# A change to a kernel

A Trainium2 kernel in raw Bass. Each change is traced through the code before it is run; then its result is given, and at the end why.

## The inputs

From the reference program:

~~~python
D_MODEL = 1024
BATCH = 1
SEQ = 512
DEPTH = 1
D_CONV = D_MODEL
CONV_K = 3
HEAD_DIM = 64
N_HEADS = D_MODEL // HEAD_DIM
N_KV_HEADS = 4
GROUP = N_HEADS // N_KV_HEADS
D_ATTN = N_HEADS * HEAD_DIM
D_KV = N_KV_HEADS * HEAD_DIM
WINDOW = 128
BLOCK = 128
ROPE_THETA = 10000.0
D_FF = 2816
N_MOD = 9
EPS = 1e-6
ADA_INIT = 0.5
NEG_INF = -1e30
IN_SPLITS = [D_CONV, D_CONV, D_CONV, D_ATTN, D_KV, D_KV, D_MODEL, D_MODEL]
IN_OFFSETS = [int(o) for o in np.cumsum(IN_SPLITS)[:-1]]
D_IN = int(sum(IN_SPLITS))
MEM_LEN = 256
MIX_WIDTH = D_MODEL
HGRN_WIDTH = MIX_WIDTH // 2
MLSTM_WIDTH = MIX_WIDTH - HGRN_WIDTH
HGRN_HEADS = 4
HGRN_HEAD_DIM = HGRN_WIDTH // HGRN_HEADS
MLSTM_HEADS = 4
MLSTM_HEAD_DIM = MLSTM_WIDTH // MLSTM_HEADS
CONV_WIDTH = 5
XATTN_HEADS = 4
XATTN_HEAD_DIM = D_MODEL // XATTN_HEADS
D_FF_2 = 4 * D_MODEL
CHUNK = 64
NORM_EPS = 1e-6
MLSTM_FGATE_BIAS = 3.0
D_IN_2 = 5 * HGRN_WIDTH + 4 * MLSTM_WIDTH + 4 * MLSTM_HEADS
_drawn_inputs = setup_inputs
def setup_inputs(seed=0):
    out = dict(first_inputs(seed))
    for name, value in second_inputs(seed + 1).items():
        if name != "x":
            out[name + "_2"] = value
    return out
def setup_inputs(seed=0):
    import zlib
    import numpy as np
    out = dict(_drawn_inputs(seed))
    spreads = {}
    factors = {'g_ffn1': 5.853,
     'sinks': 8.0,
     'g_ffn2': 6.203,
     'norm_xattn_2': 8.0,
     'norm_mem_2': 7.83,
     'hgrn_norm_2': 2.776,
     'mlstm_conv_b_2': 8.0,
     'mlstm_norm_2': 3.161,
     'norm_mlp_2': 6.451}
    for name, (base, spread) in spreads.items():
        noise = np.random.default_rng([zlib.crc32(name.encode()), seed]).standard_normal(out[name].shape)
        drawn = base * np.exp(spread * noise) if base else spread * noise
        out[name] = __import__('jax').numpy.asarray(drawn.astype(out[name].dtype))
    for name, factor in factors.items():
        out[name] = (out[name] * factor).astype(out[name].dtype)
    return out
~~~

## The kernel

This version passes the check below. Parts that the changes do not touch are left out, as marked.

~~~python
import math
from contextlib import ExitStack
import numpy as np
import concourse.bass as bass
from concourse import mybir
ALU = mybir.AluOpType
ACT = mybir.ActivationFunctionType
AX_X = mybir.AxisListType.X
F32 = mybir.dt.float32
F32R = mybir.dt.float32r
U8 = mybir.dt.uint8
P = 128
S = 512
D = 1024
DC = D // P
NB = S // P
# ... lines 17 to 23 left out
N_Q = 16
MEM = 256
NH2 = 4
# ... lines 27 to 33 stand in the diff
MLSTM_LOG_SCALE = -0.5 * math.log(P)
BIG = 1e30
V_FFN_LEN = 2 * (FF // P) + len(FF_PARTS) * DC
# ... lines 37 to 46 left out
V_HG = V_GATE + 1
V_ML = V_HG + 5 * NH2
V_WO2 = V_ML + 4 * NH2
# ... lines 50 to 55 left out
ADA_PART = (16, 36, 56, 72)
# ... lines 57 to 78 left out
def columns(*names):
    at, where = 0, {}
# ... lines 81 to 87 left out
CON, N_CON = columns(("ident", P), ("ones", P), ("rot", P), ("tri", 2 * P), ("win", 2 * P), ("sel", 8 * P))
SUM, NEG_MAX, SINK, DEN, RDEN, ROW_MAX = range(6)
def build(nc, x_in, mem_in, vec_in, con_in, rope_in, mask_in, w8_in, w6_in, out):
    with ExitStack() as ctx:
        def sb(name, shape, dt=F32):
            return ctx.enter_context(nc.sbuf_tensor(name, shape, dt))
        def sem(name):
            return ctx.enter_context(nc.semaphore(name))
        bank = [ctx.enter_context(nc.psum_tensor(f"bank{i}", [P, S], F32)) for i in range(8)]
# ... lines 97 to 113 left out
        eps_col = sb("eps_col", [P, 1])
# ... lines 115 to 122 left out
        square = [sb(f"square{i}", [P, S]) for i in range(2)]
        square_sum = sb("square_sum", [P, S])
        rstd = sb("rstd", [P, S])
        normed = [sb(f"normed{i}", [P, S]) for i in range(2)]
        gate_in = [sb(f"gate_in{i}", [P, S]) for i in range(2)]
        opnd = [sb(f"opnd{i}", [P, S]) for i in range(2)]
        WORK = 16100
        work = sb("work", [P, WORK])
        at = [0]
        def place(*shape):
            n = int(np.prod(shape))
            assert at[0] + n <= WORK, (at, n)
            a = work[:, at[0]:at[0] + n]
            at[0] += n
            return a.rearrange("p (a b) -> p a b", b=shape[1]) if len(shape) == 2 else a
# ... lines 138 to 146 left out
        probT = place(2, S)
        rope_a, rope_b = prob[0], prob[1]
        mask_f32 = qT[:, 0:4, :].rearrange("p a b -> p (a b)")[:, 0:2 * LEVELS * P]
        mask_f32 = mask_f32.rearrange("p (a b) -> p a b", b=P)
        at[0] = 0
        hg = [{n: place(S) for n in ("q", "f0", "k0", "f1", "k1", "g", "v")} for _ in range(2)]
# ... lines 153 to 160 stand in the diff
        neg_m = place(2, S)
        ml_dm = place(2, S)
        ml_qk = [(place(S), place(S)), None]
        at[0] = 7 * S
# ... lines 165 to 175 stand in the diff
        at[0] = 2 * LEVELS * P
        mem_rstd = place(MEM)
        at[0] = 4 * S
        xk = place(DC, MEM)
        xv = place(2, D)
        xq = place(DC, S)
        x_prob = [place(4, 2 * P) for _ in range(2)]
        x_probT = place(2, S)
        at[0] = 25 * S
# ... lines 185 to 188 left out
        ident = con[:, CON["ident"]:CON["ident"] + P]
        ones = con[:, CON["ones"]:CON["ones"] + P]
# ... lines 191 to 193 left out
        def vcol(name, i=0, rows=P):
            return vec[0:rows, VEC[name] + i:VEC[name] + i + 1]
# ... lines 196 to 220 left out
        op_src, op_hi, op_ready = sem("op_src"), sem("op_hi"), sem("op_ready")
        rot_done, rope_mul, rope_done = sem("rot_done"), sem("rope_mul"), sem("rope_done")
        vT_done, vtok_done = sem("vT_done"), sem("vtok_done")
# ... lines 224 to 229 left out
        gate_chain, acol_done = sem("gate_chain"), sem("acol_done")
        sig_done, fk_done = sem("sig_done"), sem("fk_done")
        lev_done, lev_taken, decay, sc_taken = sem("lev_done"), sem("lev_taken"), sem("decay"), sem("sc_taken")
# ... lines 233 to 241 stand in the diff
        out_v, stored = sem("out_v"), sem("stored")
        block = ctx.enter_context(nc.Block())
        def x_ready(eng, n, c):
# ... lines 245 to 261 left out
        def view(first, *dims):
            return bass.AP(first.tensor, first.offset, [first.ap[0], *dims])
# ... lines 264 to 277 left out
        def unit_groups():
            for h in range(NH2):
                yield h, range(V_HG + 5 * (h + 1), V_HG + 5 * (h + 2)) if h + 1 < NH2 else range(V_ML, V_ML + 5)
        def unit_dst(v):
            if v < V_ML:
                h, k = divmod(v - V_HG, 5)
                s = hg[h % 2]
                return (s["q"], s["f0"], s["f1"], gate_in[0][:], s["g"])[k]
# ... lines 286 to 291 stand in the diff
            return view(t[:, (S // 2, 2 * S)[dr]:(S // 2, 2 * S)[dr] + 1], [S, 2], [1, S // 2])
        @block.sync
        def _(sp):
# ... lines 295 to 350 left out
        def _(pool):
            n_con = CON["sel"]
            pool.dma_start(memT, mem_in).then_inc(mem_landed, 16)
            pool.dma_start(con[:, 0:n_con], con_in[:, 0:n_con]).then_inc(con_landed, 16)
            pool.wait_ge(sq_done, 1)
# ... lines 356 to 379 stand in the diff
                for c in range(1, DC - 1):
                    pool.wait_ge(sq_done, DC * n + c + 1)
                    if c > 1:
                        pool.wait_ge(sq_added, (DC - 2) * n + c - 1)
                    nc.gpsimd.tensor_tensor(square_sum[:, 0:w], square_sum[:, 0:w], square[c % 2][:, 0:w],
                                            ALU.add).then_inc(sq_added, 1)
                    if n == N_FINAL:
# ... lines 387 to 389 left out
                        nc.gpsimd.tensor_tensor(fsq_sum, fsq_sum, fsq[c % 2], ALU.add).then_inc(fsq_added, 1)
# ... lines 391 to 410 left out
        def _(act):
            nxt = [0]
            def split(v, dv=0, u=None, du=0):
# ... lines 414 to 418 left out
                nc.scalar.activation(whi[v % 2][:, 0:kc * P], raw[u % 4][:, 0:kc * P], ACT.Copy).then_inc(w_hi, 1)
            def split_next(v):
                if nxt[0] <= v + 1 < V_END:
                    split(v + 1)
                    nxt[0] = v + 2
# ... lines 424 to 448 left out
            def scaled_hi(n, c):
                x_ready(act, n, c)
                scale = fin_mix[:, 0, c:c + 1] if n == N_FINAL else gain_col(n, c)
                nc.scalar.activation(h_out(n, c)[0], norm_src(n, c), ACT.Identity, bias=zero_col[:, 0:1],
                                     scale=scale).then_inc(h_hi, 1)
# ... lines 454 to 552 left out
            def step_exp(i, S_, n_keys_lo, sink):
                act.wait_ge(neg_max, i + 1)
                for hh in range(4):
                    ins = nc.scalar.activation(S_[i % 2][:, hh, n_keys_lo:], S_[i % 2][:, hh, n_keys_lo:], ACT.Exp,
                                               bias=stat[:, i % 2, NEG_MAX, hh:hh + 1],
                                               accum_out=stat[:, i % 2, SUM, hh:hh + 1])
# ... lines 559 to 613 left out
            for c in range(DC):
                act.wait_ge(gated, DC)
                act.wait_ge(unit_done, V_WO)
                nc.scalar.activation(hhi[:, c, :], merged[:, c, :], ACT.Copy).then_inc(op_hi, 1)
# ... lines 618 to 628 left out
            nc.scalar.activation(rstd[:], bank[4][:], ACT.Ln, bias=eps2_col[:, 0:1], scale=1.0 / D).then_inc(fr_ln, 1)
            act.wait_ge(sum_done, N_FINAL + 1)
            nc.scalar.activation(square_sum[:], bank[5][:], ACT.Ln, bias=eps_col[:, 0:1],
                                 scale=1.0 / D).then_inc(rstd_ln, 1)
            act.wait_ge(fr_ln, 1)
            nc.scalar.activation(rstd[:], rstd[:], ACT.Exp, scale=-0.5).then_inc(fr_done, 1)
            act.wait_ge(rstd_ln, N_FINAL + 1)
            nc.scalar.activation(square_sum[:], square_sum[:], ACT.Exp, scale=-0.5).then_inc(rstd_done, 1)
# ... lines 637 to 640 left out
            nc.scalar.activation(row["z"][0:8, :], row["z"][0:8, :], ACT.Identity,
                                 bias=vcol("b_gate", 1, 8)).then_inc(gate_chain, 1)
            nc.scalar.activation(row["ig"][0:8, :], row["ig"][0:8, :], ACT.Identity,
                                 bias=vcol("b_gate", 0, 8)).then_inc(gate_chain, 1)
            act.wait_ge(gate_chain, 1)
            nc.scalar.activation(row["t"][0:8, :], row["z"][0:8, :], ACT.Abs).then_inc(gate_chain, 1)
            act.wait_ge(gate_chain, 3)
            nc.scalar.activation(row["t"][0:8, :], row["t"][0:8, :], ACT.Exp, scale=-1.0).then_inc(gate_chain, 1)
            act.wait_ge(gate_chain, 4)
            nc.scalar.activation(row["t"][0:8, :], row["t"][0:8, :], ACT.Ln, bias=1.0).then_inc(gate_chain, 1)
            def group_values(v):
                if V_HG <= v < V_ML and (v - V_HG) % 5 == 3:
                    h = (v - V_HG) // 5
                    act.wait_ge(vT_done, 2 + h + 1)
                    nc.scalar.activation(hg[h % 2]["v"], bank[5][:], ACT.Copy).then_inc(vtok_done, 1)
                elif v >= V_ML and (v - V_ML) % 4 == 2:
# ... lines 657 to 664 stand in the diff
                    s = hg[h % 2]
                    col = (0, 4, 8, 12, 16)[k] + h
                    act.wait_ge(evac[v % 2], v // 2 + 1)
                    if k in (1, 2):
                        f, kk, bnd = s[f"f{k - 1}"], s[f"k{k - 1}"], 4 * (k - 1) + h
                        nc.scalar.activation(kk, f, ACT.Sigmoid, bias=neg_b_in[:, col:col + 1],
                                             scale=-1.0).then_inc(sig_done, 1)
                        nc.scalar.activation(f, f, ACT.Sigmoid, bias=b_in(col)).then_inc(sig_done, 1)
                        act.wait_ge(sig_done, 4 * h + 2 * k - 1)
                        nc.scalar.activation(kk, kk, ACT.Identity, bias=zero_col[:, 0:1],
                                             scale=lbs[:, 1, bnd:bnd + 1]).then_inc(fk_done, 1)
                        act.wait_ge(sig_done, 4 * h + 2 * k)
                        nc.scalar.activation(f, f, ACT.Identity, bias=lbs[:, 0, bnd:bnd + 1],
                                             scale=lbs[:, 1, bnd:bnd + 1]).then_inc(unit_in, 1)
                    else:
                        dst, func = unit_dst(v), ACT.Identity if k == 3 else ACT.Silu
                        nc.scalar.activation(dst, dst, func, bias=b_in(col)).then_inc(unit_in, 1)
                else:
# ... lines 683 to 686 left out
                    nc.scalar.activation(dst, dst, func, bias=b_in(col)).then_inc(unit_in, 1)
            def after_unit(v):
                split_next(v + 1)
                group_unit(v)
            def silu_qk(h, k):
# ... lines 692 to 708 stand in the diff
                        d = at_ + b * P - t0
                        ins = nc.scalar.activation(sT[h % 2][:, d:d + P], ml_dm[:, dr, b * P:(b + 1) * P], ACT.Exp, bias=bias)
                        lo, hi = ((b + 1) * P, S) if dr == 0 else (0, b * P)
                        if lo < hi:
# ... lines 713 to 718 stand in the diff
                act.wait_ge(hsum_done, h + 1)
                nc.scalar.activation(square[1][:], bank[4][:], ACT.Ln, bias=eps_col[:, 0:1],
                                     scale=1.0 / P).then_inc(hln_done, 1)
                act.wait_ge(hln_done, h + 1)
                nc.scalar.activation(square[1][:], square[1][:], ACT.Exp, scale=-0.5).then_inc(hrs_done, 1)
            def head_hi(h):
                act.wait_ge(op_src, h + 1)
                nc.scalar.activation(ghi[:, h, :], opnd[h % 2][:], ACT.Copy).then_inc(op_hi, 1)
            def take_scores(h, z, dst):
# ... lines 728 to 731 left out
                nc.scalar.activation(dst, src, ACT.Copy).then_inc(sc_taken, 1)
# ... lines 733 to 736 left out
            for h, units in unit_groups():
                for sl, v in enumerate(units):
                    split_next(v)
                    group_values(v - 1)
                    if sl == 0 and h > 0:
                        act.wait_ge(o2_done, h)
                        head_square(bank[6][:])
                        head_rstd(h - 1)
# ... lines 745 to 753 stand in the diff
                        take_scores(h, ITEMS - 3, neighbours(scT))
                        take_scores(h, ITEMS - 2, halves(scT, 0))
# ... lines 756 to 762 left out
            act.wait_ge(o2_done, NH2)
            head_square(bank[6][:])
            decays(0)
            head_rstd(NH2 - 1)
# ... lines 767 to 812 stand in the diff
                if c > 0:
                    scaled_hi(N_XATTN, c - 1)
# ... lines 815 to 817 left out
            for c in range(DC + 4):
# ... lines 819 to 827 left out
                if c >= 5 and c % 2 == 1:
                    act.wait_ge(pv_out, 16 + (c - 5) // 2 + 1)
                    for e in range(2):
                        nc.scalar.activation(ghi[:, c - 5 + e, :], xq[:, c - 5 + e, :], ACT.Copy).then_inc(op_hi, 1)
# ... lines 832 to 838 left out
            def mlp(i, last):
                for c in range(DC):
# ... lines 841 to 846 left out
                    nc.scalar.activation(opnd[c % 2][:], gate_in[c % 2][:], ACT.Square).then_inc(op_src, 1)
                    act.wait_ge(op_src, 8 + c + 1 + DC * i)
                    nc.scalar.activation(ghi[:, c, :], opnd[c % 2][:], ACT.Copy).then_inc(op_hi, 1)
# ... lines 850 to 864 left out
        def _(dve):
# ... lines 866 to 872 left out
            def split_next(v):
                if nxt[0] <= v + 1 < V_END:
                    split(v + 1)
                    nxt[0] = v + 2
            def stt(out_ap, in0, scalar, in1, op0, op1):
                return nc.vector.scalar_tensor_tensor(out=out_ap, in0=in0, scalar=scalar, in1=in1, op0=op0, op1=op1)
# ... lines 879 to 897 left out
            def scaled_lo(n, c):
                scale = fin_mix[:, 0, c:c + 1] if n == N_FINAL else gain_col(n, c)
# ... lines 900 to 1134 left out
            def softmax_last(i, S_, lo, sink):
                p = i % 2
                dve.wait_ge(exp_done, i + 1)
                den = stat[:, p, SUM, :]
                if sink:
                    nc.vector.tensor_tensor(stat[:, p, DEN, :], den, stat[:, p, SINK, :], ALU.add).then_inc(den_done, 1)
                    dve.wait_ge(den_done, i + 1)
                    den = stat[:, p, DEN, :]
# ... lines 1143 to 1178 left out
            def gate_unit(v, base):
                c, k = divmod(v - base, 2)
                split_next(v)
                if k == 1:
# ... lines 1183 to 1187 left out
                    else:
# ... lines 1189 to 1191 left out
                        nc.vector.tensor_tensor(merged[:, c, :], merged[:, c, :], conv_out, ALU.add).then_inc(gated, 1)
# ... lines 1193 to 1220 left out
            def unit_evac(v):
                dve.wait_ge(unit_done, v + 1)
                if v < V_ML and (v - V_HG) % 5 == 3 and v > V_HG + 5:
                    dve.wait_ge(vT_done, 2 + (v - V_HG) // 5)
                if v >= V_ML and (v - V_ML) % 4 == 2:
                    dve.wait_ge(vT_done, 2 + NH2 + (v - V_ML) // 4)
                nc.vector.tensor_tensor(unit_dst(v), bank[v % 2][:], rstd[:], ALU.mult).then_inc(evac[v % 2], 1)
            def x_final(c):
                dve.wait_ge(rstd_done, N_FINAL + 1)
                stt(xT[:, c, :], xT[:, c, :], gain_col(N_FINAL, c), square_sum[:], ALU.mult,
                    ALU.mult).then_inc(normed_done, 1)
            scaled_lo(N_FINAL, DC - 1)
            split_next(V_GATE)
# ... lines 1234 to 1240 stand in the diff
            dve.wait_ge(fr_done, 1)
            nc.vector.tensor_tensor(R["z"], bank[2][0:8, :], rstd[0:8, :], ALU.mult)
            nc.vector.tensor_tensor(R["ig"], bank[V_GATE % 2][0:8, :], rstd[0:8, :], ALU.mult).then_inc(evac[V_GATE % 2], 1)
            split_next(V_HG)
            dve.wait_ge(gate_chain, 5)
            chain = [5]
            def link(ins):
                chain[0] += 1
                ins.then_inc(gate_chain, 1)
                dve.wait_ge(gate_chain, chain[0])
# ... lines 1251 to 1253 left out
            for dr in range(2):
                rev = (lambda t: t) if dr == 0 else (lambda t: t[:, ::-1])
                a_row = R["a"] if dr == 0 else R["z"]
                if dr == 1:
                    split_next(V_HG + 2)
                    unit_evac(V_HG + 1)
                link(nc.vector.tensor_tensor_scan(rev(R[f"cum{dr}"]), rev(R["lf"]), rev(R["lf"]), 0.0, ALU.add, ALU.bypass))
# ... lines 1261 to 1267 stand in the diff
                dve.wait_ge(hnorm_t, h + 1)
                nc.vector.tensor_tensor(opnd[h % 2][:], normed[0][:], gate, ALU.mult).then_inc(op_src, 1)
            def hg_out(h):
                dve.wait_ge(unit_in, 5 * h + 5)
                dve.wait_ge(o2_done, h + 1)
# ... lines 1273 to 1279 stand in the diff
                if m < LEVELS:
                    for dr, f in enumerate((f0, f1)):
                        fp = f.rearrange("p (j a) -> p j a", a=2)
                        nc.vector.tensor_tensor(fsrc(s, dr, m + 1).unsqueeze(2), fp[:, :, 0:1], fp[:, :, 1:2], ALU.mult)
# ... lines 1284 to 1289 left out
            def hg_item(h, z):
# ... lines 1291 to 1293 left out
                if z == 0:
                    if h > 0:
                        dve.wait_ge(o2_done, h)
# ... lines 1297 to 1312 left out
            nc.vector.tensor_scalar(acol[:].rearrange("p a b c -> p (a b c)"), bank[3][:, 0:64], MLSTM_LOG_SCALE, None,
                                    ALU.add).then_inc(acol_done, 1)
            def tap(h, k, j):
                src, w = ml[h % 2]["qk"[k]][:, j:j + S], vcol("mconv_w", DC * j + 4 * k + h)
                dst = ml_qk[h % 2][k]
                if j == 0:
                    dve.wait_ge(unit_in, 5 * NH2 + 4 * h + k + 1)
                    if h >= 2:
                        dve.wait_ge(pair_done, NB * (h - 1))
# ... lines 1322 to 1326 left out
            def taps(h, first, last):
                for i in range(first, last):
                    tap(h, *divmod(i, 5))
            def masked_rows(h):
                dve.wait_ge(neg_m_in, 16 * (h + 1))
                if h > 0:
                    dve.wait_ge(s_exp, NB * h)
                for dr in range(2):
                    nc.vector.tensor_tensor(ml_dm[:, dr, :].rearrange("p (b t) -> p b t", t=P),
                                            neg_m[:, dr, :].rearrange("p (b t) -> p b t", t=P),
                                            tri[:, dr, :].unsqueeze(1).to_broadcast([P, NB, P]), ALU.add).then_inc(dm_done, 1)
            def decayed(h, b):
                dve.wait_ge(s_exp, NB * h + b + 1)
                dve.wait_ge(pair_done, NB * h + b + 1)
                for dr in range(2):
                    t0, t1, at_ = s_range(dr, b)
# ... lines 1343 to 1360 stand in the diff
            for h, units in unit_groups():
                s = hg[h % 2]
                for sl, v in enumerate(units):
                    if sl == 0:
                        dve.wait_ge(fk_done, 2 * h + 2)
                        dve.wait_ge(unit_in, 5 * h + 3)
                        nc.vector.tensor_tensor(normed[1][:], s["k0"], s["k1"], ALU.add).then_inc(decay, 1)
# ... lines 1368 to 1387 left out
            U = V_ML
            split_next(U + 5)
            unit_evac(U + 5)
            decayed(0, 0)
            split_next(U + 6)
# ... lines 1393 to 1441 stand in the diff
                split_next(V_WO2 + c)
                if c > 0:
                    scaled_lo(N_XATTN, c - 1)
                residual(V_WO2 + c, c)
# ... lines 1446 to 1472 left out
            def mlp(i, last):
                for c in range(DC):
# ... lines 1475 to 1477 left out
                    dve.wait_ge(op_src, 8 + c - 1 + DC * i)
                    if c == 0 and isinstance(i, int) and i == 0:
                        dve.wait_ge(rstd_done, N_MLP + 1)
                    stt(gate_in[c % 2][:], bank[v % 2][:], 0.0, rstd[:], ALU.max, ALU.mult).then_inc(evac[v % 2], 1)
# ... lines 1482 to 1495 left out
        def _(pe):
            def unit(v, src, dv=0, n=S, first=None):
                kc = chunks_of(v)
                hi, lo = src
                pe.wait_ge(w_split, v + 1 + 4 * dv)
                if v >= 2 or not isinstance(dv, int):
                    pe.wait_ge(evac[v % 2], v // 2 + 2 * dv)
                wh, wl = whi[v % 2], wlo[v % 2]
                dst = bank[v % 2][:, 0:n]
                for c in range(kc):
                    if first is not None:
                        pe.wait_ge(first[0], first[1] + c + 1)
                    ws = slice(c * P, (c + 1) * P)
                    nc.tensor.matmul(dst, wh[:, ws], hi[:, c, :], start=c == 0, stop=False)
                    nc.tensor.matmul(dst, wh[:, ws], lo[:, c, :], start=False, stop=False)
                    ins = nc.tensor.matmul(dst, wl[:, ws], hi[:, c, :], start=False, stop=c == kc - 1)
                ins.then_inc(unit_done, 1)
# ... lines 1513 to 1531 left out
            def unit_part(v, src, c0, c1, first=None):
                hi, lo = src
                if c0 == 0:
                    pe.wait_ge(w_split, v + 1)
                    pe.wait_ge(evac[v % 2], v // 2)
                wh, wl, dst = whi[v % 2], wlo[v % 2], bank[v % 2]
                for c in range(c0, c1):
                    if first is not None:
                        pe.wait_ge(first[0], first[1] + c + 1)
                    ws = slice(c * P, (c + 1) * P)
                    nc.tensor.matmul(dst[:], wh[:, ws], hi[:, c, :], start=c == 0, stop=False)
                    nc.tensor.matmul(dst[:], wh[:, ws], lo[:, c, :], start=False, stop=False)
                    ins = nc.tensor.matmul(dst[:], wl[:, ws], hi[:, c, :], start=False, stop=c == DC - 1)
                if c1 == DC:
                    ins.then_inc(unit_done, 1)
# ... lines 1547 to 1549 left out
            H, G, M = (hhi, hlo), (ghi, glo), (mem_hi, mem_lo)
# ... lines 1551 to 1721 left out
            nc.tensor.matmul(bank[4][:], ones, fsq[1], start=False, stop=True).then_inc(fsum_done, 1)
            norm_sum(N_FINAL)
            gate_rows_of(bank[2], 8).then_inc(unit_done, 1)
            def group_turn(v):
                if V_HG <= v < V_ML and (v - V_HG) % 5 == 3:
                    pe.wait_ge(unit_in, v - V_HG + 1)
                    if v > V_HG + 5:
                        pe.wait_ge(vtok_done, 2 + (v - V_HG) // 5)
# ... lines 1730 to 1736 stand in the diff
            group_turn(V_HG + 3)
            pe.wait_ge(gate_chain, 14)
            for dr in range(2):
                for b in range(NB):
                    at_ = (dr * NB + b) * 8
                    ins = nc.tensor.matmul(bank[3][:, at_:at_ + 8],
# ... lines 1743 to 1748 stand in the diff
                    pe.wait_ge(lev_taken, (LEVELS + 1) * h + z - 1)
                elif z == ITEMS - 1:
# ... lines 1751 to 1777 left out
                else:
                    pe.wait_ge(decay, EVENTS * h + 4 + LEVELS)
                    dr, w = z - ITEMS + 2, S // 2
                    t0, a0 = (w, 0)[dr], (0, 2)[dr]
# ... lines 1782 to 1785 left out
            def hg_values(h):
# ... lines 1787 to 1789 left out
                pe.wait_ge(vtok_done, 2 + h + 1)
                if h > 0:
                    pe.wait_ge(hnorm_t, h)
                for b in range(NB):
                    ins = nc.tensor.matmul(bank[6][:], s["v"][:, b * P:(b + 1) * P], scT[:, b * S:(b + 1) * S],
                                           start=b == 0, stop=b == NB - 1)
# ... lines 1796 to 1802 stand in the diff
                for sl, v in enumerate(units):
                    unit_part(v, H, 0, 2)
# ... lines 1805 to 1814 left out
                    unit_part(v, H, 6, DC)
            def pair(h, b):
                pe.wait_ge(qk_done, 2 * h + 2)
                if h > 0 or b > 0:
# ... lines 1819 to 1908 stand in the diff
                unit(V_WO2 + c, G)
            unit_part(V_XQ, H, 0, 5, first=(h_ready, H_AT[N_XATTN]))
            norm_sum(N_XATTN)
            unit_part(V_XQ, H, 5, DC, first=(h_ready, H_AT[N_XATTN]))
# ... lines 1913 to 1991 left out
def pack(a):
    heads = np.array([[4 * (2 * m + half) + j for half in range(2)] for m in range(2) for j in range(4)]).ravel()
    order = (heads[:, None] * HD + np.arange(HD)).ravel()
    def swiglu(w_gu, w_down):
        gu = in_turn(tiles(w_gu[:, :FF]), tiles(w_gu[:, FF:]))
        out, at = [], 0
# ... lines 1998 to 2003 left out
    for part, (gu, down) in enumerate(swiglu(a["w1_gu"][0], a["w1_down"][0])):
        own = ada[ADA_PART[part]:ADA_PART[part + 1]]
# ... lines 2006 to 2030 left out
def pack_vectors(a):
    def cols(x):
# ... lines 2033 to 2059 left out
~~~

## The check

Each version is built for the chip and then run in the instruction-level simulator with its race detector on. The run must end, and the outputs must be finite and agree with the reference within bounds. A version can fail by a data race, a semaphore race, a deadlock, NaN or inf, wrong values, a read of memory that it has not written, or a refusal by the build. The simulator fills memory that was never written with NaN and refuses most reads of bytes that still belong to an earlier tile.

## Change 1, to the kernel above

~~~diff
--- before.py
+++ after.py
@@ -27,7 +27,6 @@
 LEVELS = 7
 ITEMS = LEVELS + 4
 EVENTS = 3 + LEVELS + 1
-ML_STEPS = 7
 MLP_PARTS = 4
 SCORE_SCALE = HD ** -0.5
 XATTN_SCALE = (D // NH2) ** -0.5
@@ -153,8 +152,10 @@
         q_fwd = place(S)
         fprod = [place(S) for _ in range(2)]
         scT = place(NB * (S + P))
-        ml = [{"q": place(S + 4), "k": place(S + 4), "v": place(S), "o": place(S)} for _ in range(2)]
+        ml = [{"q": place(S + 4), "k": place(S + 4), "v": place(NB, P + 1), "o": place(S)} for _ in range(2)]
         gate_rows = place(S)
+        floor_col = place(2 * NB * 8)
+        den_col, den_max, square_col = place(2 * NB), place(2 * NB), place(NB)
         fsq_sum, fsq = q_fwd, fprod
         assert at[0] <= WORK
         at[0] = 0
@@ -165,11 +166,11 @@
         sT = [None, place(NB * (NB + 1) * P)]
         at[0] = 13 * S
         sT[0] = place(NB * (NB + 1) * P)
-        em = place(2, S)
+        tok = place(NB, P)
+        at[0] += S
         ml_qk[1] = (place(S), place(S))
         assert at[0] <= 14 * S + 3 * S + NB * (S + P)
-        ml_h = (gate_in[1][:], square_sum[:])
-        rows_hbm = nc.dram_tensor("rows_hbm", (4, NB, S), F32)
+        rows_hbm = nc.dram_tensor("rows_hbm", (2, NB, S), F32)
         at[0] = 7 * S
         row = {n: place(S) for n in ("ig", "z", "t", "lf", "cum0", "cum1", "a")}
         at[0] = 0
@@ -233,9 +234,12 @@
         o2_done, hsq_done, hsum_done, hln_done, hrs_done, hnorm_t = (
             sem("o2_done"), sem("hsq_done"), sem("hsum_done"), sem("hln_done"), sem("hrs_done"), sem("hnorm_t"))
         tap_done, qk_done = sem("tap_done"), sem("qk_done")
-        rows_exp, rows_out, neg_m_in, em_in = sem("rows_exp"), sem("rows_out"), sem("neg_m_in"), sem("em_in")
+        floor_in, floor_done = sem("floor_in"), sem("floor_done")
+        rows_out, neg_m_in = sem("rows_out"), sem("neg_m_in")
         pair_done, dm_done, s_exp, s_done = sem("pair_done"), sem("dm_done"), sem("s_exp"), sem("s_done")
-        nd_done, abs_done, ml_step = sem("nd_done"), sem("abs_done"), sem("ml_step")
+        nd_done, den_step = sem("nd_done"), sem("den_step")
+        fwd_done, both_done, tok_sq, tok_root, tok_done, tok_turned = (
+            sem("fwd_done"), sem("both_done"), sem("tok_sq"), sem("tok_root"), sem("tok_done"), sem("tok_turned"))
         fsq_done, fsq_added, fsum_done, fr_ln, fr_done = (
             sem("fsq_done"), sem("fsq_added"), sem("fsum_done"), sem("fr_ln"), sem("fr_done"))
         unit_in = sem("unit_in")
@@ -286,6 +290,9 @@
             h, k = divmod(v - V_ML, 4)
             s = ml[h % 2]
             return (s["q"][:, 2:2 + S], s["k"][:, 2:2 + S], gate_in[0][:], s["o"])[k]
+        def token_out(dr, j, n):
+            at_ = (j % 2) * (P + 1)
+            return bank[((6, 7), (5, 3))[dr][j // 2]][:, at_:at_ + n]
         def neighbours(t):
             return view(t[:, P:P + 1], [S - P, 2], [2 * S + 2 * P, 2], [1, P])
         def halves(t, dr):
@@ -356,24 +363,18 @@
             pool.dma_start(xT[:], x_in).then_inc(x_landed, 16)
             def gate_rows_out():
                 pool.wait_ge(gate_chain, 14)
-                pool.wait_ge(rows_exp, 2)
-                for k in range(4):
-                    at_ = 32 * k + NB * (k % 2)
+                for k in range(2):
+                    at_ = 32 * k + NB * k
                     pool.dma_start(rows_hbm[k], gate_rows[at_:at_ + NB, :]).then_inc(rows_out, 16)
-                pool.wait_ge(rows_out, 64)
+                pool.wait_ge(rows_out, 32)
                 for h in range(NH2):
                     if h == 0:
                         pool.wait_ge(op_src, NH2 - 1)
                     else:
                         pool.wait_ge(s_exp, NB * h)
-                    pool.dma_start(neg_m, spread(0, h)).then_inc(neg_m_in, 16)
-                    if h == 0:
-                        pool.wait_ge(o2_done, NH2)
-                    else:
-                        pool.wait_ge(ml_step, ML_STEPS * h)
-                    pool.dma_start(em, spread(2, h)).then_inc(em_in, 16)
-            def spread(k, h):
-                first = rows_hbm[k, h:h + 1, :]
+                    pool.dma_start(neg_m, spread(h)).then_inc(neg_m_in, 16)
+            def spread(h):
+                first = rows_hbm[0, h:h + 1, :]
                 return bass.AP(first.tensor, first.offset, [[0, P], [NB * S, 2], [1, S]])
             def add_squares(n):
                 w = width(n)
@@ -657,8 +658,9 @@
                     h = (v - V_ML) // 4
                     act.wait_ge(vT_done, 2 + NH2 + h + 1)
                     if h >= 2:
-                        act.wait_ge(nd_done, 2 * (h - 1))
-                    nc.scalar.activation(ml[h % 2]["v"], bank[4][:], ACT.Copy).then_inc(vtok_done, 1)
+                        act.wait_ge(nd_done, h - 1)
+                    nc.scalar.activation(ml[h % 2]["v"][:, :, 0:P], bank[4][:].rearrange("p (b f) -> p b f", f=P),
+                                         ACT.Copy).then_inc(vtok_done, 1)
             def group_unit(v):
                 if v < V_ML:
                     h, k = divmod(v - V_HG, 5)
@@ -692,17 +694,12 @@
                 act.wait_ge(tap_done, 10 * h + 5 * k + 5)
                 nc.scalar.activation(ml_qk[h % 2][k], ml_qk[h % 2][k], ACT.Silu,
                                      bias=vcol("mconv_b", 4 * k + h)).then_inc(qk_done, 1)
-            def magnitudes(h):
-                if h > 0:
-                    act.wait_ge(hnorm_t, NH2 + h)
-                for dr in range(2):
-                    act.wait_ge(nd_done, 2 * h + dr + 1)
-                    nc.scalar.activation(ml_h[dr], bank[(5, 3)[dr]][:], ACT.Abs).then_inc(abs_done, 1)
-            def decays(h):
-                act.wait_ge(dm_done, 2 * h + 2)
-                if h >= 2:
-                    act.wait_ge(nd_done, 2 * (h - 1))
-                for b in range(NB):
+            def decays(h, first=0, last=NB):
+                if first == 0:
+                    act.wait_ge(dm_done, 2 * h + 2)
+                    if h >= 2:
+                        act.wait_ge(nd_done, h - 1)
+                for b in range(first, last):
                     for dr in range(2):
                         t0, t1, at_ = s_range(dr, b)
                         bias = acol[:, dr, b, 4 * dr + h:4 * dr + h + 1]
@@ -713,6 +710,28 @@
                             ins = nc.scalar.activation(sT[h % 2][:, at_ + lo - t0:at_ + hi - t0], neg_m[:, dr, lo:hi], ACT.Exp,
                                                        bias=bias)
                     ins.then_inc(s_exp, 1)
+            def forward(h):
+                act.wait_ge(den_step, 4 * h + 4)
+                if h > 0:
+                    act.wait_ge(tok_turned, h)
+                for j in range(NB):
+                    nc.scalar.activation(tok[:, j, :], token_out(0, j, P), ACT.Copy,
+                                         scale=den_col[:, j:j + 1]).then_inc(fwd_done, 1)
+            def token_norm(h):
+                for j in range(NB):
+                    act.wait_ge(both_done, NB * h + j + 1)
+                    ins = nc.scalar.activation(square[0][:, j * P:(j + 1) * P], tok[:, j, :], ACT.Square,
+                                               accum_out=square_col[:, j:j + 1])
+                ins.then_inc(tok_sq, 1)
+                act.wait_ge(tok_sq, h + 1)
+                nc.scalar.activation(square_col, square_col, ACT.Ln, bias=eps_col[:, 0:1],
+                                     scale=1.0 / P).then_inc(tok_root, 1)
+                act.wait_ge(tok_root, 2 * h + 1)
+                nc.scalar.activation(square_col, square_col, ACT.Exp, scale=-0.5).then_inc(tok_root, 1)
+                act.wait_ge(tok_root, 2 * h + 2)
+                for j in range(NB):
+                    ins = nc.scalar.activation(tok[:, j, :], tok[:, j, :], ACT.Copy, scale=square_col[:, j:j + 1])
+                ins.then_inc(tok_done, 1)
             def head_square(src):
                 nc.scalar.activation(square[0][:], src, ACT.Square).then_inc(hsq_done, 1)
             def head_rstd(h):
@@ -745,9 +764,8 @@
                     if sl == 1 and h > 0:
                         head_hi(h - 1)
                     if sl == 1 and h == 0:
-                        act.wait_ge(gate_chain, 14)
-                        for r0 in (64, 96):
-                            nc.scalar.activation(gate_rows[r0:r0 + 8, :], gate_rows[r0:r0 + 8, :], ACT.Exp).then_inc(rows_exp, 1)
+                        act.wait_ge(floor_in, 1)
+                        nc.scalar.activation(floor_col, bank[7][:, 0:2 * NB * 8], ACT.Exp).then_inc(floor_done, 1)
                     if sl == 4:
                         if h > 0:
                             act.wait_ge(o2_done, h)
@@ -767,46 +785,41 @@
             after_unit(U + 5)
             head_hi(NH2 - 1)
             after_unit(U + 6)
+            after_unit(U + 7)
             silu_qk(1, 0)
             silu_qk(1, 1)
+            decays(1, 0, 2)
             group_values(U + 6)
-            decays(1)
-            after_unit(U + 7)
-            magnitudes(0)
-            act.wait_ge(ml_step, ML_STEPS)
-            head_square(ml_h[0])
+            forward(0)
+            decays(1, 2, NB)
             after_unit(U + 8)
-            head_rstd(NH2)
+            token_norm(0)
+            after_unit(U + 9)
             head_hi(NH2)
-            after_unit(U + 9)
+            after_unit(U + 10)
             silu_qk(2, 0)
+            forward(1)
             silu_qk(2, 1)
-            decays(2)
-            after_unit(U + 10)
-            magnitudes(1)
-            act.wait_ge(ml_step, 2 * ML_STEPS)
-            head_square(ml_h[0])
+            decays(2, 0, 2)
             after_unit(U + 11)
             group_values(U + 10)
+            decays(2, 2, NB)
             after_unit(U + 12)
-            head_rstd(NH2 + 1)
+            token_norm(1)
+            after_unit(U + 13)
             head_hi(NH2 + 1)
-            after_unit(U + 13)
+            after_unit(U + 14)
             silu_qk(3, 0)
             silu_qk(3, 1)
-            decays(3)
-            after_unit(U + 14)
+            decays(3, 0, 2)
+            forward(2)
             group_values(U + 14)
-            magnitudes(2)
-            act.wait_ge(ml_step, 3 * ML_STEPS)
-            head_square(ml_h[0])
+            decays(3, 2, NB)
+            token_norm(2)
             after_unit(U + 15)
-            head_rstd(NH2 + 2)
             head_hi(NH2 + 2)
-            magnitudes(3)
-            act.wait_ge(ml_step, 4 * ML_STEPS)
-            head_square(ml_h[0])
-            head_rstd(NH2 + 3)
+            forward(3)
+            token_norm(3)
             head_hi(NH2 + 3)
             for c in range(DC):
                 split_next(V_WO2 + c)
@@ -1234,7 +1247,8 @@
             for dr in range(2):
                 for t in "qk":
                     for cols in (slice(0, 2), slice(S + 2, S + 4)):
-                        ins = nc.vector.memset(ml[dr][t][:, cols], 0.0)
+                        nc.vector.memset(ml[dr][t][:, cols], 0.0)
+                ins = nc.vector.memset(ml[dr]["v"][:, :, P:P + 1], 1.0)
             ins.then_inc(pad_done, 1)
             R = {k: t[0:8, :] for k, t in row.items()}
             dve.wait_ge(unit_done, V_GATE + 1)
@@ -1261,7 +1275,7 @@
                 link(nc.vector.tensor_tensor(a_row, R["ig"], R[f"cum{dr}"], ALU.subtract))
                 link(nc.vector.tensor_tensor_scan(rev(R["t"]), rev(a_row), rev(a_row), 0.0, ALU.max, ALU.max))
                 nc.vector.tensor_scalar(gate_rows[32 * dr:32 * dr + 8, :], R["t"], -1.0, None, ALU.mult)
-                link(stt(gate_rows[64 + 32 * dr:72 + 32 * dr, :], R["t"], -1.0, R[f"cum{dr}"], ALU.mult, ALU.subtract))
+                link(stt(R[f"cum{dr}"], R["t"], -1.0, R[f"cum{dr}"], ALU.mult, ALU.subtract))
             def head_out(h, src, gname, gate):
                 dve.wait_ge(hrs_done, h + 1)
                 stt(normed[0][:], src, vcol(gname, h % NH2), square[1][:], ALU.mult, ALU.mult).then_inc(hnorm_t, 1)
@@ -1273,7 +1287,8 @@
                 head_out(h, bank[6][:], "hgrn_g", hg[h % 2]["g"])
             def ml_out(h):
                 dve.wait_ge(unit_in, 5 * NH2 + 4 * h + 4)
-                head_out(NH2 + h, ml_h[0], "mlstm_g", ml[h % 2]["o"])
+                dve.wait_ge(tok_turned, h + 1)
+                stt(opnd[h % 2][:], bank[4][:], vcol("mlstm_g", h), ml[h % 2]["o"], ALU.mult, ALU.mult).then_inc(op_src, 1)
             def update(s, m):
                 f0, f1 = fsrc(s, 0, m), fsrc(s, 1, m)
                 n, blk = S >> (m + 1), 1 << m
@@ -1343,18 +1358,29 @@
                     w = sT[h % 2][:, at_:at_ + t1 - t0]
                     ins = nc.vector.tensor_tensor(w, w, bank[2][:, t0:t1], ALU.mult)
                 ins.then_inc(s_done, 1)
-            def steps(h):
-                n = ML_STEPS * h
-                dve.wait_ge(em_in, 16 * (h + 1))
+            def denominators(h):
+                dve.wait_ge(nd_done, h + 1)
                 for dr in range(2):
-                    dve.wait_ge(abs_done, 2 * h + dr + 1)
-                    nc.vector.tensor_tensor(ml_h[dr], ml_h[dr], em[:, dr, :], ALU.max).then_inc(ml_step, 1)
-                    dve.wait_ge(ml_step, n + 3 * dr + 1)
-                    nc.vector.reciprocal(ml_h[dr], ml_h[dr]).then_inc(ml_step, 1)
-                    dve.wait_ge(ml_step, n + 3 * dr + 2)
-                    nc.vector.tensor_tensor(ml_h[dr], bank[6 + dr][:], ml_h[dr], ALU.mult).then_inc(ml_step, 1)
-                dve.wait_ge(ml_step, n + 6)
-                nc.vector.tensor_tensor(ml_h[0], ml_h[0], ml_h[1], ALU.add).then_inc(ml_step, 1)
+                    for i in range(2):
+                        at_ = NB * dr + 2 * i
+                        den = token_out(dr, 2 * i, 2 * P + 2).rearrange("p (j f) -> p j f", f=P + 1)[:, :, P:P + 1]
+                        ins = nc.vector.tensor_copy(den_col[:, at_:at_ + 2].unsqueeze(2), den)
+                ins.then_inc(den_step, 1)
+                if h == 0:
+                    dve.wait_ge(floor_done, 1)
+                dens, larger = (c.rearrange("p (d j) -> p d j", j=NB) for c in (den_col, den_max))
+                dve.wait_ge(den_step, 4 * h + 1)
+                stt(larger, dens, -1.0, view(floor_col[:, h:h + 1], [8 * NB + 4, 2], [8, NB]), ALU.mult,
+                    ALU.max).then_inc(den_step, 1)
+                dve.wait_ge(den_step, 4 * h + 2)
+                nc.vector.tensor_tensor(larger, larger, dens, ALU.max).then_inc(den_step, 1)
+                dve.wait_ge(den_step, 4 * h + 3)
+                nc.vector.reciprocal(den_col, den_max).then_inc(den_step, 1)
+            def both(h):
+                for j in range(NB):
+                    dve.wait_ge(fwd_done, NB * h + j + 1)
+                    stt(tok[:, j, :], token_out(1, j, P), den_col[:, NB + j:NB + j + 1], tok[:, j, :], ALU.mult,
+                        ALU.add).then_inc(both_done, 1)
             def after_unit(v):
                 split_next(v + 1)
                 unit_evac(v)
@@ -1393,49 +1419,61 @@
             hg_out(NH2 - 1)
             operand_lo(J_Y2 + NH2 - 1, NH2 - 1)
             decayed(0, 1)
-            after_unit(U + 6)
-            taps(1, 0, 4)
+            taps(1, 0, 3)
             decayed(0, 2)
-            taps(1, 4, 10)
+            unit_evac(U + 6)
+            split_next(U + 7)
+            taps(1, 3, 5)
+            decayed(0, 3)
+            taps(1, 5, 8)
+            unit_evac(U + 7)
             masked_rows(1)
-            decayed(0, 3)
-            after_unit(U + 7)
-            steps(0)
+            taps(1, 8, 10)
+            denominators(0)
+            split_next(U + 8)
+            both(0)
+            decayed(1, 0)
             after_unit(U + 8)
-            decayed(1, 0)
             decayed(1, 1)
             ml_out(0)
+            taps(2, 0, 2)
+            decayed(1, 2)
             after_unit(U + 9)
             operand_lo(J_Y2 + NH2, NH2)
-            taps(2, 0, 4)
-            decayed(1, 2)
-            taps(2, 4, 10)
+            decayed(1, 3)
+            taps(2, 2, 5)
             masked_rows(2)
-            decayed(1, 3)
             after_unit(U + 10)
-            steps(1)
+            denominators(1)
+            both(1)
+            taps(2, 5, 10)
             after_unit(U + 11)
+            decayed(2, 0)
             after_unit(U + 12)
-            decayed(2, 0)
             decayed(2, 1)
             ml_out(1)
-            after_unit(U + 13)
+            taps(3, 0, 2)
+            decayed(2, 2)
+            unit_evac(U + 13)
             operand_lo(J_Y2 + NH2 + 1, NH2 + 1)
-            taps(3, 0, 4)
-            decayed(2, 2)
-            taps(3, 4, 10)
+            decayed(2, 3)
+            split_next(U + 14)
+            taps(3, 2, 5)
             masked_rows(3)
-            decayed(2, 3)
-            after_unit(U + 14)
+            unit_evac(U + 14)
+            split_next(U + 15)
+            taps(3, 5, 10)
+            denominators(2)
+            both(2)
             decayed(3, 0)
-            steps(2)
             after_unit(U + 15)
             decayed(3, 1)
             ml_out(2)
+            decayed(3, 2)
             operand_lo(J_Y2 + NH2 + 2, NH2 + 2)
-            decayed(3, 2)
             decayed(3, 3)
-            steps(3)
+            denominators(3)
+            both(3)
             ml_out(3)
             operand_lo(J_Y2 + NH2 + 3, NH2 + 3)
             for c in range(DC):
@@ -1730,7 +1768,11 @@
                     turn_values(gate_in[0], bank[5], NB)
                 elif v >= V_ML and (v - V_ML) % 4 == 2:
                     pe.wait_ge(unit_in, v - V_HG + 1)
-                    pe.wait_ge(hln_done, NH2 - 1 + (v - V_ML) // 4)
+                    n = (v - V_ML) // 4
+                    if n < 2:
+                        pe.wait_ge(hln_done, NH2 - 1 + n)
+                    else:
+                        pe.wait_ge(op_src, NH2 + n - 1)
                     turn_values(gate_in[0], bank[4], NB)
             for k in range(5):
                 unit(V_HG + k, H)
@@ -1743,6 +1785,12 @@
                                            row["a" if dr == 0 else "z"][0:8, b * P:(b + 1) * P],
                                            ident[0:8, 0:8], start=True, stop=True)
             ins.then_inc(acol_done, 1)
+            for dr in range(2):
+                for b in range(NB):
+                    at_ = (dr * NB + b) * 8
+                    ins = nc.tensor.matmul(bank[7][:, at_:at_ + 8], row[f"cum{dr}"][0:8, b * P:(b + 1) * P],
+                                           ident[0:8, 0:8], start=True, stop=True)
+            ins.then_inc(floor_in, 1)
             def hg_item(h, z):
                 s = hg[h % 2]
                 if 2 <= z < ITEMS - 1:
@@ -1796,7 +1844,7 @@
                 ins.then_inc(o2_done, 1)
             def head_sum(h):
                 pe.wait_ge(hsq_done, h + 1)
-                if NH2 - 1 <= h < 2 * NH2 - 1:
+                if h == NH2 - 1:
                     pe.wait_ge(vtok_done, 2 + h + 2)
                 nc.tensor.matmul(bank[4][:], ones, square[0][:], start=True, stop=True).then_inc(hsum_done, 1)
             for h, units in unit_groups():
@@ -1819,90 +1867,100 @@
                     pe.wait_ge(s_done, NB * h + b)
                 q, k = ml_qk[h % 2]
                 nc.tensor.matmul(bank[2][:], k[:, b * P:(b + 1) * P], q, start=True, stop=True).then_inc(pair_done, 1)
-            def num_den(h, b):
+            def values_over(h, b):
                 pe.wait_ge(s_done, NB * h + b + 1)
                 if b == 0:
                     pe.wait_ge(vtok_done, 2 + NH2 + h + 1)
                     if h > 0:
-                        pe.wait_ge(ml_step, ML_STEPS * h)
+                        pe.wait_ge(both_done, NB * h)
                     else:
                         pe.wait_ge(hnorm_t, NH2)
-                v = ml[h % 2]["v"][:, b * P:(b + 1) * P]
-                last = b == NB - 1
+                        pe.wait_ge(floor_done, 1)
+                first = ((0, 0), (0, 2), (0, 0), (2, 2))
+                final = ((1, 1), (3, 3), (3, 1), (3, 3))
                 for dr in range(2):
                     t0, t1, at_ = s_range(dr, b)
-                    for lhs, dst in ((v, bank[6 + dr]), (ones, bank[(5, 3)[dr]])):
-                        if dr == 1 and b > 0:
-                            nc.tensor.matmul(dst[:, 0:b * P], lhs, sT[h % 2][:, at_:at_ + b * P], start=False, stop=False)
-                        own = b * P - t0 if dr == 1 else 0
-                        ins = nc.tensor.matmul(dst[:, t0 + own:t1], lhs, sT[h % 2][:, at_ + own:at_ + t1 - t0], start=b == 0,
-                                               stop=last)
-                    if last:
-                        ins.then_inc(nd_done, 1)
+                    for j in range(t0 // P, t1 // P):
+                        i, d = 2 * dr + j // 2, at_ + j * P - t0
+                        ins = nc.tensor.matmul(token_out(dr, j, P + 1), sT[h % 2][:, d:d + P], ml[h % 2]["v"][:, b, :],
+                                               start=(b, j) == first[i], stop=(b, j) == final[i])
+                if b == NB - 1:
+                    ins.then_inc(nd_done, 1)
+            def turn_back(h):
+                pe.wait_ge(tok_done, h + 1)
+                if h < NH2 - 1:
+                    pe.wait_ge(vtok_done, 2 + NH2 + h + 2)
+                else:
+                    pe.wait_ge(op_src, NH2 + h)
+                for j in range(NB):
+                    ins = nc.tensor.transpose(bank[4][:, j * P:(j + 1) * P], tok[:, j, :], ident)
+                ins.then_inc(tok_turned, 1)
             U = V_ML
             hg_values(NH2 - 1)
             unit(U + 5, H)
             head_sum(NH2 - 1)
             pair(0, 0)
             unit_part(U + 6, H, 0, 4)
-            num_den(0, 0)
+            values_over(0, 0)
             pair(0, 1)
             unit_part(U + 6, H, 4, DC)
-            num_den(0, 1)
+            values_over(0, 1)
             pair(0, 2)
             unit_part(U + 7, H, 0, 4)
-            group_turn(U + 6)
-            num_den(0, 2)
+            values_over(0, 2)
             pair(0, 3)
             unit_part(U + 7, H, 4, DC)
-            num_den(0, 3)
+            values_over(0, 3)
+            group_turn(U + 6)
             unit(U + 8, H)
             pair(1, 0)
-            head_sum(NH2)
             unit_part(U + 9, H, 0, 4)
-            num_den(1, 0)
+            values_over(1, 0)
+            turn_back(0)
             pair(1, 1)
             unit_part(U + 9, H, 4, DC)
-            num_den(1, 1)
+            values_over(1, 1)
             pair(1, 2)
             unit_part(U + 10, H, 0, 4)
-            num_den(1, 2)
+            values_over(1, 2)
             pair(1, 3)
             unit_part(U + 10, H, 4, DC)
-            num_den(1, 3)
+            values_over(1, 3)
             unit(U + 11, H)
             group_turn(U + 10)
             unit(U + 12, H)
             pair(2, 0)
-            head_sum(NH2 + 1)
             unit_part(U + 13, H, 0, 4)
-            num_den(2, 0)
+            values_over(2, 0)
+            turn_back(1)
             pair(2, 1)
             unit_part(U + 13, H, 4, DC)
-            num_den(2, 1)
+            values_over(2, 1)
             pair(2, 2)
             unit_part(U + 14, H, 0, 4)
-            num_den(2, 2)
+            values_over(2, 2)
             pair(2, 3)
             unit_part(U + 14, H, 4, DC)
-            num_den(2, 3)
+            values_over(2, 3)
+            unit_part(U + 15, H, 0, 4)
             pair(3, 0)
             group_turn(U + 14)
-            unit(U + 15, H)
-            num_den(3, 0)
+            unit_part(U + 15, H, 4, DC)
+            values_over(3, 0)
+            turn_back(2)
             pair(3, 1)
-            head_sum(NH2 + 2)
             unit_part(V_WO2, G, 0, 2, first=(op_ready, J_Y2))
-            num_den(3, 1)
+            values_over(3, 1)
             pair(3, 2)
             unit_part(V_WO2, G, 2, 4, first=(op_ready, J_Y2))
-            num_den(3, 2)
+            values_over(3, 2)
             pair(3, 3)
             unit_part(V_WO2, G, 4, 6, first=(op_ready, J_Y2))
-            num_den(3, 3)
+            values_over(3, 3)
+            unit_part(V_WO2 + 1, G, 0, 6)
             unit_part(V_WO2, G, 6, 7, first=(op_ready, J_Y2))
-            unit_part(V_WO2 + 1, G, 0, 7)
-            head_sum(NH2 + 3)
+            unit_part(V_WO2 + 1, G, 6, 7)
+            turn_back(3)
             unit_part(V_WO2, G, 7, DC, first=(op_ready, J_Y2))
             unit_part(V_WO2 + 1, G, 7, DC)
             for c in range(2, DC):
~~~

### Trace

1. The diff, in order.
- Constants: `ML_STEPS` goes.
- Layout: `ml[..]["v"]` becomes `[NB, P+1]`. New `floor_col`, `den_col`, `den_max`, `square_col`. `tok` replaces `em`, `ml_h` goes, `rows_hbm` shrinks to 2 rows.
- Semaphores: `rows_exp`, `em_in`, `abs_done`, `ml_step` go; `floor_*`, `den_step`, `fwd_done`, `both_done`, `tok_*` come.
- `token_out` maps to banks 6, 7 (dr 0) and 5, 3 (dr 1).
- Pool: two row DMAs, only `neg_m` loads.
- ACT: strided value copy, split `decays`, `forward`, `token_norm`, floor exp, new order.
- DVE: ones columns, `cum` in place, `denominators`, `both`, new `ml_out`, new order.
- PE: floor columns into bank 7, `values_over`, `turn_back`, new `group_turn` waits and order.

2. Space. hg takes 14S, `q_fwd` S, `fprod` 2S: 8704. `scT` adds 2560: 11264. Each `ml` is 516+516+516+512 = 2060, so 15384; `gate_rows` 15896; `floor_col` 15960; the three small ones 15980, under 16100. `sT[0]` is 13S..18S, `tok` 18S..19S, the skipped S leads to 20S, so `ml_qk[1]` stays at 20S..22S and the assert holds.

3. Ones column. `memset(ml[dr]["v"][:, :, P:P + 1], 1.0)` precedes the DVE's gate chain, and PE waits `gate_chain` 14 before the mLSTM. The value copy writes only `[:, :, 0:P]`. Can anything printed overwrite column P? hg and scT end at 11264, below `ml`. Closed.

4. Floor. `link(stt(R[f"cum{dr}"], R["t"], -1.0, R[f"cum{dr}"], ...))` yields -t-cum, the old exponent, with the same number of links, so 14 still holds. PE puts row r of block (dr, b) at column 32dr+8b+r. The view from h with steps 36 and 8 gives 32dr+4dr+h+8j: row 4dr+h, as `acol` picks. Last index 3+36+24 = 63, in bounds.
`cum0` and `cum1` lie on `hg[1]` k1 and g. Is PE still reading when those are refilled? ACT waits `floor_in` 1 at slot 1, before k1's unit at slot 3. DVE's g write waits a `unit_done` issued later on PE, and the Trainium skill (TensorE) states that MATMULs complete in program order. Closed.
Bank 7 is next written, in printed code, by `values_over(0, 0)`, which waits `floor_done`. The banks of `hg_item` are left out.

5. PSUM groups. dr 0, b=0 visits j=0..3; b=1 visits 1..3; b=3 visits 3. dr 1, b=0 visits 0; b=2 visits 0..2; b=3 visits 0..3. `first` by bank: 6 at (0,0), 7 at (0,2), 5 at (0,0), 3 at (2,2): each is the first visit of its bank. Does the second block lose data, as j=1 in bank 6 has no start? By the Trainium skill (PSUM), the start cleared the whole bank's bits, so j=1 overwrites first and adds later; it uses disjoint columns 129..257. `final`: (1,1), (3,3), (3,1), (3,3), each the last visit. A pair takes 258 of 512 columns. The product is sT-block^T times v: tokens on partitions, features in columns, column 128 the sum. Correct.

6. First overwrite of those banks. Bank 6 waits `hnorm_t` 4. For h>0 all wait `both_done` 4h; `both` follows the DVE's `denominators` and every `fwd_done`, so both readers are finished.

7. Denominators. `den_step` rises 4 per head; waits 4h+1, 4h+2, 4h+3 match copies, stt, max. max(max(-den, floor), den) is max(|den|, floor). `den_col` order is 4dr+2i+j; `forward` reads j, `both` reads NB+j. Could `both` read a stale reciprocal on the same engine? It waits `fwd_done`, which ACT raises only after `den_step` 4h+4. Could copies of h+1 overwrite a scale ACT is reading? `both(h)` waited all four `fwd_done`. Closed. Each stt has one PSUM input.

8. `tok`. `forward(0)` overwrites old `scT` space; it waits den_step, hence `nd_done`, after `hg_values(3)` on PE. `forward(h)` waits `tok_turned` h. `token_norm` waits `both_done` per block, `tok_sq` before Ln, `tok_root` 2h+1 and 2h+2 before each dependent read. `square[0]`'s last PE reader was head_sum(3); ACT waited its `hsum_done` in `head_rstd(NH2 - 1)`. The row sum over 128 features with 1/P and eps is the old mean. Copy takes a per-partition scale, where the older code uses Identity; the Trainium skill (ScalarE) allows scale pointers and names no exclusion for Copy, though builder acceptance is not shown.

9. Bank 4. group_turn(U+6) waits `hln_done` 4. turn_back(0) waits `vtok_done` 8, the head 1 values taken. group_turn(U+10) waits `op_src` 5, that is ml_out(0). turn_back(1) waits vtok 9; group_turn(U+14) waits op_src 6; turn_back(2) vtok 10; turn_back(3) op_src 7, ml_out(2). Every reader is covered.
`ml_out(h)` rewrites `opnd[h % 2]`: was the old copy read? It follows `token_norm(h)`, which on ACT comes after head_hi(NH2+h-2). Covered.

10. Slot reuse. `decays(h)` and the value copy for h>=2 wait `nd_done` h-1, with one increment per head: head h-2 finished. Pool's `neg_m` load waits `s_exp` 4h. `rows_out` 32 is the full total of two DMAs.

11. Deadlock, head 0 to 1. DVE: evac U+6, split U+8, decayed(0,3), evac U+7, masked_rows(1) (`s_exp` 4 already there), denominators(0). PE reaches `values_over(0, 3)` after U+7, whose weights were split after U+5. ACT does U+6, U+7, decays(1,0..1), takes the values PE turned in group_turn(U+6), then forward(0); `both(0)` proceeds. decayed(1,0) needs s_exp 5 and pair(1,0): both present. ACT's U+8 needs DVE's evac of U+8, which needs split U+10 from ACT's same after_unit, begun first. token_norm(0) feeds turn_back(0), then pair(1,1), then decayed(1,1), ml_out(0).

12. Head 1 to 2. masked_rows(2) needs s_exp 8, done. silu_qk(2, 0) needs `tap_done` 25, given by taps(2,2,5) before both(1). forward(1) sits before silu_qk(2, 1), which needs taps(2,5,10), issued after both(1). Were these swapped there would be a cycle; as written there is none. decays(2) then frees decayed(2,0), while PE passes U+11, group_turn(U+10), U+12, pair(2,0).

13. Last heads. All taps(3) precede denominators(2), so silu_qk(3) and decays(3,0..1) run before forward(2). PE does U+15 first part, pair(3,0), group_turn(U+14) on op_src 6, the rest of U+15; DVE's split U+17 needs that unit and ACT's hi part in after_unit(U+15), reached after token_norm(2). turn_back(2) waits tok_done 3, ready. `V_WO2 + 1` parts 0..6 follow the op_ready waits of parts 4..6, and part 6 that of `V_WO2`. turn_back(3) precedes only chunk 7. No cycle.

14. Weighing. No printed line gives a race, a bad count, a cycle or an altered formula. The riskiest new access is bank 4 shared by value turns and `turn_back`, closed by `pe.wait_ge(op_src, NH2 + n - 1)` and the `vtok_done` wait. What remains open is the hidden `hg_item` banks and the Copy with a pointer scale. The forecast is a pass.

Verdict before the run: it passes the check (chance of passing: 87 in 100).

### Result

The version passed the check.

## Why change 1 passed

A near version failed with a data race:

~~~text
RaceCondition: Single-core race (core 0)
READ(work) without proper synchronization with prior op WRITE(work) which is DVE instruction #1590, but this READ is only synchronized with DVE instructions through #1589.
Prior Instruction I-6985 : DVE TensorScalarPtr wait:S[den_step]>=1 out=[dt.float32@work_set+15968:[[16100, 128], [1, 8]]] in=[dt.float32@work_set+15960:[[16100, 128], [1, 8]], -1, dt.float32@work_set+15896:[[16100, 128], [36, 2], [8, 4]]] op0=AluOpType.mult reverse0=False op1=AluOpType.max reverse1=False apply_transpose=False is_tensor_scalar_addr=False is_scalar_tensor_tensor=True is_tensor_tensor_scan=False negate_second_output=False 
[cut]
~~~

From that version to this one (the hunks that bear on the fault; 3 others are left out):

~~~diff
--- before.py
+++ after.py
@@ -712,5 +712,5 @@
                     ins.then_inc(s_exp, 1)
             def forward(h):
-                act.wait_ge(den_step, 3 * h + 3)
+                act.wait_ge(den_step, 4 * h + 4)
                 if h > 0:
                     act.wait_ge(tok_turned, h)
@@ -1370,8 +1370,10 @@
                     dve.wait_ge(floor_done, 1)
                 dens, larger = (c.rearrange("p (d j) -> p d j", j=NB) for c in (den_col, den_max))
-                dve.wait_ge(den_step, 3 * h + 1)
-                stt(larger, dens, -1.0, view(floor_col[:, h:h + 1], [8 * NB + 4, 2], [8, NB]), ALU.mult, ALU.max)
+                dve.wait_ge(den_step, 4 * h + 1)
+                stt(larger, dens, -1.0, view(floor_col[:, h:h + 1], [8 * NB + 4, 2], [8, NB]), ALU.mult,
+                    ALU.max).then_inc(den_step, 1)
+                dve.wait_ge(den_step, 4 * h + 2)
                 nc.vector.tensor_tensor(larger, larger, dens, ALU.max).then_inc(den_step, 1)
-                dve.wait_ge(den_step, 3 * h + 2)
+                dve.wait_ge(den_step, 4 * h + 3)
                 nc.vector.reciprocal(den_col, den_max).then_inc(den_step, 1)
             def both(h):
~~~

The change turns the denominator work into a chain of short dependent steps on tiny columns, all on DVE. The most fragile link is in `denominators`. One `stt` writes `larger` (`den_max`), and the next instruction, `nc.vector.tensor_tensor(larger, larger, dens, ALU.max)`, reads it.

The passing version ends the `stt` with `.then_inc(den_step, 1)` and puts `dve.wait_ge(den_step, 4 * h + 2)` before the max. Copies, `stt`, max and reciprocal give four increments per head, so `forward` waits for `4 * h + 4`.

The near version left the `stt` unsignalled, counted three per head, and ran the max with no wait. Its message names DVE #1590, TensorScalarPtr I-6985. That instruction writes eight values at `work_set+15968`, reads eight at 15960, and reads 15896 with steps 36 and 8. Those operands are `den_max`, `den_col` and `floor_col`. The reader's own record is cut, but it is synchronized only through #1589, so it is likely the max that follows.

The deciding rule stands in the message and in the Trainium skill (VectorE): program order and the DRAIN do not make a same-engine read-after-write safe without a semaphore. The skill measured stale reads in such pairs on trn2. This pair on a chip is not run.

The trace in hindsight. The forecast was right. Step 7 decided it: it matched waits 4h+1, 4h+2 and 4h+3 to copies, `stt` and max, the link the near version lacked.

One clause of step 7 is false: "Each stt has one PSUM input". The `stt` in `denominators` has none, since `dens` and `floor_col` both lie in SBUF. Those in `both` and `ml_out` have one each.

Step 4's "k1's unit at slot 3" rests on the left-out `group_unit` call; k1's unit has `sl` 2. Step 5's block ranges rest on the left-out body of `s_range`.

The pass settles, for the build and simulator, the Copy with a pointer scale (step 8) and the hidden `hg_item` banks (step 4).

To carry over. When a change adds a chain of small in-place DVE operations, check that between each producer and its very next reader stands a wait for a count that covers the producer, or an explicit drain, and recount the per-head total in every wait on that semaphore, on the other engines too.
